# A change to a kernel

A Trainium2 kernel in raw Bass. Each change is traced through the code before it is run; then its result is given, and at the end why.

## The inputs

From the reference program:

~~~python
D_MODEL = 1024
BATCH = 1
SEQ = 256
DEPTH = 1
HEAD_DIM = 64
N_ATTN_HEADS = (D_MODEL // 2) // HEAD_DIM
ATTN_WIDTH = N_ATTN_HEADS * HEAD_DIM
MOBA_BLOCK = 256
MOBA_TOPK = 3
Q_CHUNK = 128
SGU_WIDTH = D_MODEL // 2
N_SGU_GROUPS = 8
SGU_GROUP_DIM = SGU_WIDTH // N_SGU_GROUPS
SGU_CHUNK = 128
D_FF = 4 * D_MODEL
N_MOD = 6
IN_WIDTH = 3 * ATTN_WIDTH + 2 * SGU_WIDTH + 2 * D_MODEL
EPS = 1e-6
_first_inputs = first_inputs
_narrow_inputs = first_inputs
DEPTH_2 = 2
GRID_W = 64
CTX_LEN = 256
MLA_HEADS = 8
Q_LORA = 256
KV_LORA = 128
QK_NOPE = 64
QK_ROPE = 32
V_HEAD = 64
QK_HEAD = QK_NOPE + QK_ROPE
ROPE_BASE = 10000.0
Q_BLOCK = 128
FNET_GROUPS = 4
FNET_GROUP_DIM = 64
FNET_C = FNET_GROUPS * FNET_GROUP_DIM
CONV_C = 256
CONV_W = 31
N_BRANCH = 3
PEER_HEADS = 8
N_KEYS = 128
N_EXPERTS = N_KEYS * N_KEYS
D_KEY = 128
PEER_TOPK = 16
PEER_CHUNK = 128
KV_IN = KV_LORA + QK_ROPE
REST_SPLITS = [Q_LORA, Q_LORA + FNET_C, Q_LORA + FNET_C + 2 * CONV_C]
def setup_inputs(seed=0):
    out = dict(first_inputs(seed))
    for name, value in second_inputs(seed + 1).items():
        if name != "x":
            out[name + "_2"] = value
    return out
def setup_inputs(seed=0):
    import zlib
    import numpy as np
    out = dict(_drawn_inputs(seed))
    spreads = {}
    factors = {'ctx_2': 8.0,
     'c_ctx_2': 8.0,
     'b_mod_2': 8.0,
     'g_norm1_2': 8.0,
     'g_ckv_2': 8.0,
     'w_ukv_2': 4.322,
     'g_cq_2': 8.0,
     'w_uq_2': 8.0,
     'g_qn_2': 8.0,
     'g_kn_2': 8.0,
     'b_dw_2': 8.0,
     'g_cln_2': 8.0,
     'b_cln_2': 8.0,
     'wb_attn_2': 4.219,
     'g_norm2_2': 8.0,
     'w_query_2': 3.843,
     'sub_keys_2': 3.848,
     'u_tab_2': 4.317,
     'v_tab_2': 3.868}
    for name, (base, spread) in spreads.items():
        noise = np.random.default_rng([zlib.crc32(name.encode()), seed]).standard_normal(out[name].shape)
        drawn = base * np.exp(spread * noise) if base else spread * noise
        out[name] = jnp.asarray(drawn.astype(out[name].dtype))
    for name, factor in factors.items():
        out[name] = (out[name] * factor).astype(out[name].dtype)
    return out
~~~

## The kernel

This version passes the check below. Parts that the changes do not touch are left out, as marked.

~~~python
import concourse.bass as bass
from concourse import mybir
from contextlib import ExitStack
P = 128
D = 1024
DT = D // P
SEQ = 256
TALL = 2 * SEQ
EPS = 1e-6
LAYERS = 2
HEADS1, HD1 = 8, 64
SGU_W, SGU_G = 512, 8
FF_T = 4096 // P
MH, QK, NOPE, ROPE, VH = 8, 96, 64, 32, 64
# ... lines 15 to 40 left out
def two_blocks_kernel(nc, A, out):
# ... lines 42 to 45 left out
    MUL, ADD, SUB = ALU.mult, ALU.add, ALU.subtract
    ctx = ExitStack()
    with ctx:
# ... lines 49 to 51 left out
        def sem(name):
            if name not in sems:
                sems[name] = ctx.enter_context(nc.semaphore(name))
            return sems[name]
        X = sb("X", [P, DT, TALL])
        H = sb("H", [P, DT, TALL])
# ... lines 58 to 71 left out
        cond2 = sb("cond2", [P, DT, 2])
        mod1 = sb("mod1", [P, 48])
        mod2 = sb("mod2", [P, LAYERS, 48, 2])
        onecol = sb("onecol", [P, 31])
# ... lines 76 to 78 left out
        stat = sb("stat", [P, 4, 16])
# ... lines 80 to 90 left out
        def view(at, *shape, dt=None, parts=P):
            n = 1
            for s in shape:
                n *= s
            words = n if dt is None else (n + 1) // 2
            assert at + words <= ARENA
            ap = arena[0:parts, at:at + words]
            if dt is not None:
                ap = ap.bitcast(dt)
            if len(shape) == 2:
                ap = ap.rearrange("p (a b) -> p a b", b=shape[1])
            if len(shape) == 3:
                ap = ap.rearrange("p (a b c) -> p a b c", b=shape[1], c=shape[2])
            if len(shape) == 4:
                ap = ap.rearrange("p (a b c d) -> p a b c d", b=shape[1], c=shape[2], d=shape[3])
            return ap
# ... lines 107 to 120 left out
        sq1 = view(20992, DT, SEQ)
        mask1 = view(23040, 2, SEQ)
# ... lines 123 to 128 stand in the diff
        PT2 = view(10240, 2, 4, SEQ)
        P2 = view(12288, 16, TALL)
# ... lines 131 to 152 left out
        sqx = view(12288, DT, TALL)
# ... lines 154 to 187 left out
        chunks = []
        def chunk(name, src, kt, n):
# ... lines 190 to 233 stand in the diff
                    chunk(("zg", l, j, b), win[:, :, at:at + 512], 8, 512)
                    chunk(("wb", l, j, b), rows(A[wb][l])[:, :, j * 512:(j + 1) * 512], kt, 512)
            for j in range(2):
                chunk(("out2", l, j), rows(A["w_out_2"][l])[:, :, j * 512:(j + 1) * 512], 8, 512)
            for j in range(2):
                chunk(("wq", l, j), rows(A["w_query_2"][l])[:, :, j * 512:(j + 1) * 512], 8, 512)
        chunk_at = {c[0]: i for i, c in enumerate(chunks)}
# ... lines 241 to 244 left out
        TILES = [(l, t) for l in range(LAYERS) for t in range(QC[l] // P, TALL // P)]
        def streams(l):
            return range(QC[l] // SEQ, 2)
        ATT = [("a1", None, 0, SEQ)] + [(f"a2{l}{s}", l, s * SEQ, (s + 1) * SEQ) for l in range(LAYERS) for s in streams(l)]
# ... lines 249 to 251 left out
        def _(pe):
# ... lines 253 to 257 left out
            def bank(name, routing=False):
                b = NA + turns[1] % 2 if routing else turns[0] % NA
                turns[routing] += 1
                group[name] = [None, b]
                newest[0] = name
                if uses[b]:
                    pe.wait_ge(sem(f"bank_free{b}"), uses[b])
                uses[b] += 1
                return ps[:, b, :]
            def full(last, name=None):
                group[name or newest[0]][0] = fulls[0]
                fulls[0] += 1
                last.then_inc(sem("psum_full"), 1)
# ... lines 271 to 276 left out
            def acc_mm(o, lhs, rhs):
                n = len(lhs)
                for k in range(n):
                    last = mm(o, lhs[k], rhs[k], start=(k == 0), stop=(k == n - 1))
                return last
            def features(name, w, col, src, kt, c0, c1, m=P, first=False):
                o = bank(name)
                for k in range(kt):
                    if first:
                        h_ready(k)
                    last = mm(o[0:m, 0:c1 - c0], w[:, k, col:col + m], src[:, k, c0:c1], start=(k == 0), stop=(k == kt - 1))
                full(last)
            turned = [0]
            def turn(name, n, j):
                turned[0] += 1
                pe.wait_ge(sem("rows_copied"), turned[0])
                o = ps[:, group[name][1], :]
                for t in range(4):
                    last = pe.transpose(o[:, (4 * j + t) * n:(4 * j + t + 1) * n], yev[0:n, (j % 2) * 512 + t * P:(j % 2) * 512 + (t + 1) * P], ident[0:n, 0:n])
                if j < 11:
                    last.then_inc(sem("rows_turned"), 1)
                else:
                    full(last, name)
            def modulation(name, parts, lhs, n, these=range(12)):
                for j in these:
                    if j == 0:
                        bank(name, True)
                    w = weights((*parts, j))
                    o = bank((name, "rows", j))
                    full(acc_mm(o[0:n, :], lhs, [w[:, k, :] for k in range(8)]))
                    done_with_weights()
                    if j:
                        turn(name, n, j - 1)
# ... lines 310 to 319 stand in the diff
                    pe.wait_ge(sem("squares_added"), summed)
                for k in (0, DT - 1) if summed else range(DT):
                    pe.wait_ge(sem("squares_ready"), DT * norms[0] + k + 1)
                    last = mm(o[:, 0:c1 - c0], ones[:, :], sq[:, k, c0:c1], start=(k == 0), stop=(k == DT - 1))
# ... lines 324 to 330 stand in the diff
                ktiles = nk // P
                for i in range(16 + 5):
                    if i < 16:
                        h, t = i // 2, i % 2
                        lhs, rhs = scores_of(h, t)
                        o = bank((tag, "s", i))
                        full(mm(o[:, 0:nk], lhs, rhs, start=True, stop=True))
                    if 0 <= i - 3 < 16:
                        pe.wait_ge(sem(f"{tag}_probs"), i - 2)
                        o = bank((tag, "t", i - 3))
                        for kt in range(ktiles):
                            last = pe.transpose(o[:, kt * P:(kt + 1) * P], prob[:, i - 3, kt * P:(kt + 1) * P], ident[:, :])
                        full(last)
                    if 0 <= i - 5 < 16 and (i - 5) % 2:
                        h = (i - 5) // 2
                        pe.wait_ge(sem(f"{tag}_probsT"), 2 * h + 2)
# ... lines 347 to 358 stand in the diff
                for t in range(4):
                    if j in (2, 4):
                        if t < 2:
                            o = bank(("in1", j, t))
                            full(acc_mm(o, [H[:, k, X0 + t * P:X0 + (t + 1) * P] for k in range(8)], [w[:, k, :] for k in range(8)]))
# ... lines 364 to 369 stand in the diff
            pe.wait_ge(sem("qkv1_ready"), 10)
            attention("a1", q1, k1, lambda kt: v1[:, kt, :], PT1, P1, 0, SEQ, scores1)
            pe.wait_ge(sem("sgu_ready"), 2)
            for p in range(4):
                o = bank(("sg", p))
                for c in range(2):
                    last = mm(o[:, c * SEQ:(c + 1) * SEQ], vs1[:, c, p * P:(p + 1) * P], wsg1[:, 2 * p:2 * p + 2, :], start=True, stop=True)
                full(last)
            pe.wait_ge(sem("mix1_ready"), 12)
            wa, ws = weights("pa1"), weights("ps1")
            for n in range(DT):
                o = bank(("mg1", n))
                acc_mm(o[:, 0:SEQ], [wa[:, k, n * P:(n + 1) * P] for k in range(4)], [att1[:, k, :] for k in range(4)])
# ... lines 383 to 414 stand in the diff
                for t in range(2):
                    features(("cq", l, t), w, KV_IN + t * P, H, 8, c0, TALL)
                done_with_weights()
                w = weights(("inB", l))
                for t in range(c0 // P, 4):
                    o = bank(("zf", l, t))
                    full(acc_mm(o[:, 0:FN_C], [H[:, k, t * P:(t + 1) * P] for k in range(8)], [w[:, k, :] for k in range(8)]))
                done_with_weights()
                w = weights(("inC", l))
                for t in (0, 2, 1, 3):
                    features(("zc", l, t), w, t * P, H, 8, c0, TALL)
                done_with_weights()
                pe.wait_ge(sem("lat_squares"), 2 * l + 1)
                o = bank(("ss_ckv", l))
                full(mm(o, ones[:, :], lsq[:, 0, :], start=True, stop=True))
                pe.wait_ge(sem("lat_squares"), 2 * l + 2)
                o = bank(("ss_cq", l))
                full(acc_mm(o[:, 0:TALL - c0], [ones[:, :]] * 2, [lsq[:, 1 + k, c0:TALL] for k in range(2)]))
                pe.wait_ge(sem("zf_ready"), 4 if l == 0 else 6)
                for s in streams(l):
                    for c in range(2):
                        o = bank(("dt", l, s, c))
                        full(acc_mm(o, [zft[:, 2 * s + t, c * P:(c + 1) * P] for t in range(2)], [dft[:, t, :] for t in range(2)]))
                for s in streams(l):
                    pe.wait_ge(sem("dft_ready"), 2 * (s + 1) if l == 0 else 6)
                    o = bank(("dc", l, s))
                    for c in range(2):
                        last = acc_mm(o[:, c * SEQ:(c + 1) * SEQ], [dftc[:, 0, :], dftc[:, 1, :]],
                                      [g1f[:, 2 * s + c, 0:SEQ], g1f[:, 2 * s + c, SEQ:512]])
                    full(last)
# ... lines 445 to 447 left out
                for t in range(4):
                    o = bank(("v", l, t))
                    full(mm(o, ckvn[:, t * P:(t + 1) * P], vcols, start=True, stop=True))
                sums = bank(("hsum", l), True)
                for i in range(16 + 1):
                    if i < 16:
                        h = i % 8
                        if i < 8:
                            o = bank(("hp", l, i))
                            full(mm(o[0:NOPE, :], wkv[:, 0, h * P:h * P + NOPE], ckvn[:, :], start=True, stop=True))
# ... lines 458 to 464 left out
                    if i >= 1:
                        k = i - 1
                        a = 0 if k < 8 else c0
                        pe.wait_ge(sem("head_squares"), 16 * l + i)
                        last = mm(sums[0:16, a:TALL], onecol[0:QK, 15 - k:31 - k], hsq[:, k % 3, a:TALL], start=(k == 0), stop=(k == 15))
# ... lines 470 to 477 stand in the diff
                    full(mm(o[0:QK, 0:TALL - a], ident[0:16, k:k + 1].to_broadcast([16, QK]), hrs[:, a:TALL], start=True, stop=True))
                pe.wait_ge(sem("conv_ready"), l + 1)
                o = bank(("cmean", l))
                full(acc_mm(o[:, 0:TALL - c0], [ones[:, :]] * 2, [acc[:, c, c0:TALL] for c in range(2)]))
# ... lines 482 to 485 left out
                o = bank(("cvar", l))
                full(acc_mm(o[:, 0:TALL - c0], [ones[:, :]] * 2, [csq[:, c, c0:TALL] for c in range(2)]))
                for i in range(2, 16 + 4):
                    if i < 16:
                        spread_root(i)
                    if i >= 4 and i % 2 == 0:
                        pair = (i - 4) // 2
                        pe.wait_ge(sem("head_normed"), 16 * l + 2 * pair + 2)
                        o = bank(("hr", l, pair))
                        src = kT if pair < 4 else qT
# ... lines 496 to 503 stand in the diff
                        continue
                    def scores2(h, t):
# ... lines 506 to 509 left out
                for j in range(2):
                    for b, (k0, kt) in enumerate([(0, 4), (4, 2), (6, 2)]):
                        wz = weights(("zg", l, j, b))
                        for t in range(4):
                            features(("zg", l, j, b, t), wz, t * P, H, 8, c0, TALL)
                        done_with_weights()
                        wb = weights(("wb", l, j, b))
                        for t in range(4):
                            o = bank(("br", l, j, b, t))
                            full(acc_mm(o[:, 0:TALL - c0], [wb[:, k, t * P:(t + 1) * P] for k in range(kt)],
# ... lines 520 to 527 left out
                norm(("ss_n2", l), sqx, c0, TALL, summed=3 + l)
                mine = [t for ll, t in TILES if ll == l]
                def hidden(n, tt, first=False):
                    for a in range(2):
                        o = bank(("ht", n, a), True)
# ... lines 533 to 584 left out
                both = [weights(("wq", l, j)) for j in range(2)]
# ... lines 586 to 634 left out
        def _(sp):
            sp.dma_start(vec[:, :], A["vec"]).then_inc(sem("vec_loaded"), 16)
            sp.dma_start(ident[:, :], A["ident"]).then_inc(sem("ident_set"), 16)
# ... lines 638 to 643 left out
            sp.dma_start(X[:, :, SEQ:], A["xT"]).then_inc(sem("x_loaded"), 16)
            sp.dma_start(X[:, :, 0:SEQ], A["ctxT"]).then_inc(sem("ctx_loaded"), 16)
            sp.dma_start(mask1, A["mask"]).then_inc(sem("mask_loaded"), 16)
            sp.dma_start(wsg1, A["wsgT"]).then_inc(sem("wsg_loaded"), 16)
            for p in range(4):
                for a in range(2):
                    sp.dma_start(bsg1[64 * a:64 * a + 64, p, :], A["b_sgu"][0, 2 * p + a:2 * p + a + 1, :].to_broadcast([64, P])).then_inc(sem("bsg_loaded"), 16)
            sp.dma_start(dft[:, :, :], A["dft"]).then_inc(sem("const_loaded"), 16)
            sp.dma_start(dftc[:, :, :], A["dftc"]).then_inc(sem("const_loaded"), 16)
            sp.dma_start(ropet[:, :, :], A["rope"]).then_inc(sem("const_loaded"), 16)
            sp.dma_start(rotm[:, :], A["rotm"]).then_inc(sem("const_loaded"), 16)
            sp.dma_start(gqk[:, :], A["gqk"]).then_inc(sem("const_loaded"), 16)
            sp.dma_start(iota16[:, :], A["iota16"]).then_inc(sem("const_loaded"), 16)
            for i in range(RING, len(chunks)):
                weight(i)
                for l in range(LAYERS):
                    if chunks[i][0] == ("out2", l, 1):
                        sp.wait_ge(sem("heads_ready"), 8 * (l + 1))
                        sp.dma_start(keys, A["keys"][l]).then_inc(sem("keys_loaded"), 16)
# ... lines 663 to 666 left out
        def _(dve):
            chain = [0]
            def link(ins):
                chain[0] += 1
                ins.then_inc(sem("dve_chain"), 1)
                dve.wait_ge(sem("dve_chain"), chain[0])
            root_no = [0]
            def mean_square(name, v, n, m=P, width=TALL):
                p = full_bank(dve, name)
                link(dve.tensor_scalar(out=v, in0=p[0:m, 0:width], scalar1=1.0 / n, scalar2=EPS, op0=MUL, op1=ADD))
                dve.sem_inc(free(name), 1)
                dve.sem_inc(sem("var_ready"), 1)
            def rsqrt(v, r, tmp):
                root_no[0] += 1
                dve.wait_ge(sem("root_ready"), root_no[0])
                link(dve.reciprocal(r, r))
# ... lines 683 to 688 stand in the diff
                mean_square(name, varb[:, c0:c1], D, width=c1 - c0)
                rsqrt(varb[:, c0:c1], rstd[:, c0:c1], H[:, 0, c0:c1])
                for k in range(DT):
                    dve.tensor_tensor(out=H[:, k, c0:c1], in0=X[:, k, c0:c1], in1=rstd[:, c0:c1], op=MUL).then_inc(sem("xn_ready"), 1)
            def attention(tag, prob, nk, scale, mask):
                for i in range(16 + 1):
                    if i < 16:
                        p = full_bank(dve, (tag, "s", i))
                        if mask is not None:
                            link(dve.tensor_tensor(out=p[:, 0:nk], in0=p[:, 0:nk], in1=mask[:, i % 2, :], op=ADD))
                        link(dve.tensor_reduce(out=stat[:, 0, i:i + 1], in_=p[:, 0:nk], axis=AX.X, op=ALU.max))
                        dve.tensor_scalar(out=stat[:, 1, i:i + 1], in0=stat[:, 0, i:i + 1], scalar1=-scale, scalar2=None, op0=MUL).then_inc(sem(f"{tag}_max"), 1)
                    if i >= 1:
                        dve.wait_ge(sem(f"{tag}_exp"), i)
                        link(dve.reciprocal(stat[:, 3, i - 1:i], stat[:, 2, i - 1:i]))
                        dve.tensor_scalar(out=prob[:, i - 1, 0:nk], in0=prob[:, i - 1, 0:nk], scalar1=stat[:, 3, i - 1:i], scalar2=None, op0=MUL).then_inc(sem(f"{tag}_probs"), 1)
            dve.memset(ones[:, :], 1.0).then_inc(sem("ones_set"), 1)
            dve.memset(acts[:, :, :], 0.0)
            link(dve.memset(onecol[:, :], 0.0))
            dve.memset(onecol[:, 15:16], 1.0)
# ... lines 709 to 713 left out
            for i, name in enumerate(("c", "c_ctx_2", "c_2")):
                last = dve.tensor_scalar(out=cond[:, i, :], in0=V(name), scalar1=0.5, scalar2=None, op0=MUL)
# ... lines 716 to 719 left out
            link(dve.scalar_tensor_tensor(out=cond[:, :, :], in0=ct, scalar=1.0, in1=cond[:, :, :], op0=ADD, op1=MUL))
            link(dve.tensor_copy(cond2[:, :, :], cond[:, 1:3, :].rearrange("p a k -> p k a")))
            dve.sem_inc(sem("cond_ready"), 1)
            def modulations1():
                p = full_bank(dve, "mod1")
                link(dve.tensor_tensor(out=mod1[:, :], in0=p[:, 0:48], in1=V("b_ada"), op=ADD))
                dve.sem_inc(free("mod1"), 1)
                gate_norm(gs[:, 0, :, 0], V("g_mix"), mod1[:, 8:16], 0)
                gate_norm(gs[:, 1, :, 0], V("g_ffn"), mod1[:, 32:40], 0)
                link(dve.tensor_scalar(out=half[:, :, 0], in0=mod1[:, 16:24], scalar1=0.5, scalar2=None, op0=MUL))
# ... lines 730 to 735 stand in the diff
            rsqrt(stat[:, 1, 0:2], stat[:, 2, 0:2], stat[:, 3, 0:2])
            for c in range(2):
                last = dve.tensor_scalar(out=vs1[:, c, :], in0=vs1[:, c, :], scalar1=stat[:, 2, c:c + 1], scalar2=None, op0=MUL)
# ... lines 739 to 741 left out
            attention("a1", P1, SEQ, 1.0, mask1)
            dve.wait_ge(sem("bsg_loaded"), 128)
            for p4 in range(4):
                p = full_bank(dve, ("sg", p4))
                for c in range(2):
                    for a in range(2):
                        rr = slice(64 * a, 64 * a + 64)
                        last = dve.scalar_tensor_tensor(out=ysg1[rr, p4, c * P:(c + 1) * P], in0=p[rr, c * SEQ + a * P:c * SEQ + (a + 1) * P],
                                                        scalar=V("g_sgu")[rr, p4:p4 + 1], in1=bsg1[rr, p4, :], op0=MUL, op1=ADD)
                link(last)
                dve.sem_inc(free(("sg", p4)), 1)
                dve.tensor_tensor(out=ysg1[:, p4, :], in0=ysg1[:, p4, :], in1=u1[:, p4, :], op=MUL).then_inc(sem("mix1_ready"), 1)
            dve.wait_ge(sem("gates1"), 16)
            for t in range(DT):
                p = full_bank(dve, ("mg1", t))
                link(dve.scalar_tensor_tensor(out=mt1[:, t % 2, :, :], in0=gate1[:, t, :, :], scalar=1.0,
                                              in1=p.rearrange("p (a b) -> p a b", a=2), op0=ADD, op1=MUL))
# ... lines 759 to 766 stand in the diff
                        last = dve.scalar_tensor_tensor(out=X[:, t, a:b], in0=p[:, a - c0:b - c0], scalar=gate(t, s), in1=X[:, t, a:b], op0=MUL, op1=ADD)
                    link(last)
                    dve.sem_inc(free(name_of(t)), 1)
                    dve.sem_inc(sem("x_ready"), 1)
                    if t >= 2:
                        dve.wait_ge(sem("squares_ready"), DT * norms[0] + t)
                        last = dve.tensor_tensor(out=sq[:, 0, :], in0=sq[:, 0, :], in1=sq[:, t - 1, :], op=ADD)
                        link(last)
                dve.sem_inc(sem("squares_added"), 1)
# ... lines 776 to 782 stand in the diff
                dve.scalar_tensor_tensor(out=X[:, k, SEQ:], in0=X[:, k, SEQ:], scalar=V("g_final")[:, k:k + 1], in1=rstd[:, SEQ:],
                                         op0=MUL, op1=MUL).then_inc(sem("x_ready"), 1)
            norms[0] += 1
            def modulations2(l):
                p = full_bank(dve, ("mod2", l))
                link(dve.tensor_tensor(out=mod2[:, l, :, :], in0=p[:, 0:96].rearrange("p (a b) -> p a b", b=2),
                                       in1=V("b_mod", l).unsqueeze(2).to_broadcast([P, 48, 2]), op=ADD))
                dve.sem_inc(free(("mod2", l)), 1)
            tile_no = 0
            dve.wait_ge(sem("const_loaded"), 16 * 6)
# ... lines 793 to 800 stand in the diff
                dve.tensor_scalar(out=lnh[:, 0:2], in0=V("g_cln", l), scalar1=0.5, scalar2=None, op0=MUL)
                dve.tensor_scalar(out=lnh[:, 2:4], in0=V("b_cln", l), scalar1=0.5, scalar2=None, op0=MUL)
                link(dve.tensor_scalar(out=half[:, :, :], in0=mod2[:, l, 16:24, :], scalar1=0.5, scalar2=None, op0=MUL))
                dve.sem_inc(sem("mod_ready"), 1)
                h_from(("ss_n1", l), 0, TALL)
                dve.wait_ge(sem("pad_clear"), l + 1)
                for c in range(2):
                    dve.wait_ge(sem("glu_parts"), 2 * l + c + 1)
                    s0 = c0 // SEQ
                    src = cth[:, c0:TALL].rearrange("p (s t) -> p s t", t=SEQ)
                    oth = cah[:, c0:TALL].rearrange("p (s t) -> p s t", t=SEQ)
                    link(dve.scalar_tensor_tensor(out=upad[:, c, s0:2, CV_W // 2:CV_W // 2 + SEQ], in0=src, scalar=1.0, in1=oth, op0=ADD, op1=MUL))
# ... lines 813 to 816 left out
                link(dve.scalar_tensor_tensor(out=ckvn, in0=ckv, scalar=V("g_ckv", l), in1=rstd[:, :], op0=MUL, op1=MUL))
                dve.sem_inc(sem("ckvn_ready"), 1)
                rsqrt(cqvar[:, c0:], cqrs[:, c0:], ltmp[:, c0:])
                for t in range(2):
                    last = dve.scalar_tensor_tensor(out=cqn[:, t, c0:], in0=cq[:, t, c0:], scalar=V("g_cq", l)[:, t:t + 1], in1=cqrs[:, c0:], op0=MUL, op1=MUL)
# ... lines 822 to 844 left out
                def rotate(pair):
                    p = full_bank(dve, ("hr", l, pair))[NOPE:QK, :].rearrange("p (e t) -> p e t", e=2)
                    two = [ROPE, 2, SEQ]
                    dst = (kT if pair < 4 else qT)[NOPE:QK, 2 * pair % 8:2 * pair % 8 + 2, SEQ:TALL]
                    tmp = rtmp[NOPE:QK, :].rearrange("p (e t) -> p e t", e=2)
                    dve.tensor_tensor(out=dst, in0=dst, in1=ropet[NOPE:QK, 0, SEQ:].unsqueeze(1).to_broadcast(two), op=MUL)
                    link(dve.tensor_tensor(out=tmp, in0=p, in1=ropet[NOPE:QK, 1, SEQ:].unsqueeze(1).to_broadcast(two), op=MUL))
                    dve.sem_inc(free(("hr", l, pair)), 1)
                    link(dve.tensor_tensor(out=dst, in0=dst, in1=tmp, op=ADD))
# ... lines 854 to 856 left out
                link(dve.tensor_scalar(out=mu[:, c0:], in0=p[:, 0:wq], scalar1=1.0 / CV_C, scalar2=None, op0=MUL))
# ... lines 858 to 865 left out
                for i in range(2, 16 + 4):
# ... lines 867 to 870 left out
                    if i == 4:
                        rsqrt(varb[:, c0:], rstd[:, c0:], mu[:, c0:])
                        link(dve.tensor_tensor(out=acc[:, :, c0:], in0=acc[:, :, c0:], in1=rstd[:, c0:].unsqueeze(1).to_broadcast([P, 2, wq]), op=MUL))
                        dve.sem_inc(sem("ln_ready"), 1)
                    if i == 9:
                        dve.wait_ge(sem("ln_tanh"), l + 1)
                        link(dve.scalar_tensor_tensor(out=br[:, 6:8, c0:], in0=csq[:, :, c0:], scalar=1.0, in1=acc[:, :, c0:], op0=ADD, op1=MUL))
                        dve.sem_inc(sem("conv_done"), 1)
# ... lines 879 to 886 stand in the diff
                        for t in range(4):
                            f = 4 * j + t
                            dve.wait_ge(sem("gates2"), 24 * l + i + 1)
                            p = full_bank(dve, ("br", l, j, b, t))
                            dst = m2[:, f, c0:] if b == 0 else br2[:, i % 2, c0:]
                            link(dve.scalar_tensor_tensor(out=dst, in0=sig2[:, i % 2, c0:], scalar=1.0, in1=p[:, 0:wq], op0=ADD, op1=MUL))
                            dve.sem_inc(free(("br", l, j, b, t)), 1)
                            dve.sem_inc(sem("gates_used"), 1)
                            if b:
                                link(dve.tensor_tensor(out=m2[:, f, c0:], in0=m2[:, f, c0:], in1=br2[:, i % 2, c0:], op=ADD))
# ... lines 897 to 899 left out
                residual(lambda t: ("out2", l, t), lambda t, s: half[:, t, s:s + 1], c0, streams(l), sqx[:, :, c0:])
                h_from(("ss_n2", l), c0, TALL)
# ... lines 902 to 988 left out
                def eight(n, i, it):
                    t0 = n * P + i * SLOTS
                    for j in range(SLOTS):
# ... lines 992 to 996 left out
                        dve.scalar_tensor_tensor(out=Us[:, j, :], in0=ps[:, b:b + 2, :].rearrange("p a b -> p (a b)"), scalar=1.0,
                                                 in1=Us[:, j, :], op0=MUL, op1=MUL, accum_out=dots[:, j:j + 1]).then_inc(sem("dots"), 1)
                        if j % QUAD == QUAD - 1:
# ... lines 1000 to 1003 left out
                            dve.tensor_tensor(out=diag, in0=gel[:, a:a + QUAD], in1=gateT[:, n % 2, bass.ds(it * SLOTS + (i * SLOTS + a), QUAD)],
                                              op=MUL).then_inc(sem("acts"), 1)
# ... lines 1006 to 1011 left out
                for step in STEPS[:-1]:
                    route(tile_no, step)
# ... lines 1014 to 1030 left out
        def _(act):
            link_no = [0]
            def link(ins):
                link_no[0] += 1
                ins.then_inc(sem("act_chain"), 1)
                act.wait_ge(sem("act_chain"), link_no[0])
            def A_(o, i, f=ACT.Copy, **kw):
                return act.activation(o, i, f, **kw)
            def evac(name, o, m=slice(0, P), width=None, f=ACT.Copy, **kw):
# ... lines 1040 to 1050 stand in the diff
                nroot[0] += 1
                act.wait_ge(sem("var_ready"), nroot[0])
                A_(o, v, ACT.Sqrt).then_inc(sem("root_ready"), 1)
            def modulate(which, nh, mod, shift, ss, c0, nmod):
                act.wait_ge(sem("mod_ready"), nmod)
                for k in range(DT):
                    act.wait_ge(sem("xn_ready"), DT * (nh - 1) + k + 1)
                    for s in ss:
                        cs = slice(max(c0, s * SEQ), (s + 1) * SEQ)
                        gi = 0 if mod is mod1 else s
                        bias = mod[:, shift + k:shift + k + 1] if mod is mod1 else mod[:, nmod - 2, shift + k, s:s + 1]
                        last = A_(H[:, k, cs], H[:, k, cs], ACT.Identity, bias=bias, scale=gs[:, which, k, gi:gi + 1])
                    last.then_inc(sem("h_ready"), 1)
            def attention(tag, prob, pt, dst, nk, scale, done):
                kts = nk // P
                for i in range(16 + 5):
                    if i < 16:
                        act.wait_ge(sem(f"{tag}_max"), i + 1)
                        p = full_bank(act, (tag, "s", i))
                        link(A_(prob[:, i, 0:nk], p[:, 0:nk], ACT.Exp, bias=stat[:, 1, i:i + 1], scale=scale, accum_out=stat[:, 2, i:i + 1]))
# ... lines 1071 to 1078 left out
                    if 0 <= i - 5 < 16 and (i - 5) % 2:
                        h = (i - 5) // 2
                        r = slice(64 * (h % 2), 64 * (h % 2) + 64)
# ... lines 1082 to 1091 stand in the diff
                    if j >= 2:
                        act.wait_ge(sem("rows_turned"), 11 * modulations + j - 1)
                    link(evac((name, "rows", j), yev[0:n, (j % 2) * 512:(j % 2 + 1) * 512], m=slice(0, n)))
                    act.sem_inc(free((name, "rows", j)), 1)
                    act.sem_inc(sem("rows_copied"), 1)
            act.wait_ge(sem("cond_half"), 1)
            A_(condt[:, :], cond[:, :, :].rearrange("p a b -> p (a b)"), ACT.Tanh).then_inc(sem("cond_tanh"), 1)
            rows("mod1", 1)
# ... lines 1100 to 1106 stand in the diff
                    if j in (2, 4) and t >= 2:
                        continue
                    name = ("in1", j, t)
# ... lines 1110 to 1124 left out
                    if j < 3:
                        act.sem_inc(sem("qkv1_ready"), 1)
                    if j == 4:
                        link(A_(vsq1[:, t, :], vs1[:, t, :], ACT.Square, accum_out=ssg1[:, t:t + 1]))
                        if t == 1:
                            act.sem_inc(sem("vs_squares"), 1)
# ... lines 1131 to 1147 stand in the diff
            nh = 2
            for l in range(LAYERS):
                c0 = QC[l]
                wq = TALL - c0
                if l == 0:
# ... lines 1153 to 1159 stand in the diff
                A_(lsq[:, 0, :], ckv, ACT.Square).then_inc(sem("lat_squares"), 1)
                act.sem_inc(free(("ckv", l)), 1)
# ... lines 1162 to 1182 left out
                root(varb[:, :], rstd[:, :])
                root(cqvar[:, c0:], cqrs[:, c0:])
# ... lines 1185 to 1194 left out
                for i in range(16):
# ... lines 1196 to 1199 left out
                    if i >= 3:
                        act.wait_ge(sem("squares_summed"), 15 * l + i - 2)
# ... lines 1202 to 1209 stand in the diff
                root(varb[:, c0:], rstd[:, c0:])
                act.wait_ge(sem("ln_ready"), l + 1)
                for c in range(2):
# ... lines 1213 to 1221 stand in the diff
                i = 0
                for j in range(2):
# ... lines 1224 to 1231 left out
                squares(c0, TALL, sqx)
                root(varb[:, c0:], rstd[:, c0:])
                nh += 1
                modulate(1, nh, mod2, 24, streams(l), c0, 2 + l)
                mine = [t for ll, t in TILES if ll == l]
                s4 = sc.rearrange("p (h q) k -> p h q k", q=2)
                def route(n, step):
                    if step == "residue":
# ... lines 1240 to 1243 left out
                    elif step in ("scores 0", "scores 1"):
                        act.wait_ge(sem("hs_ready"), n + 1)
                        a = int(step[-1])
# ... lines 1247 to 1303 left out
        @block.gpsimd
        def _(pool):
# ... lines 1306 to 1311 stand in the diff
                for e in (0, SEQ + CV_W // 2):
                    last = pool.memset(upad[:, :, :, e:e + CV_W // 2], 0.0)
                last.then_inc(sem("pad_clear"), 1)
                for tt in [t for ll, t in TILES if ll == l]:
# ... lines 1316 to 1318 left out
                    def gather(table, dst, used, arrived, it, c):
                        pool.wait_ge(sem(used), it * SEG + (t0 + QUAD * (c + 1)))
                        pool.sem_inc(sem("pool_paced"), 1)
                        for j in range(QUAD):
                            s = QUAD * (c % 2) + j
                            off = bass.IndirectOffsetOnAxis(idl[:, c % 4, j:j + 1], 0)
                            pool.indirect_dma_start(dst[:, s, :], None, table, off).then_inc(sem(f"{arrived}{s}"), 16)
# ... lines 1326 to 1329 left out
                    def sixteen(it, last_one):
                        for c in range(4):
                            if not (last_one and c == 3):
                                indices(it, c + 1)
                                gather(A["u_tab"], Us, "dots", "u_arrived", it, c + 1)
                            gather(A["v_tab"], Vs, "outputs", "v_arrived", it, c)
                    pool.wait_ge(sem("idx_ready"), n + 1)
                    indices(0, 0)
                    gather(A["u_tab"], Us, "dots", "u_arrived", 0, 0)
# ... lines 1339 to 1343 left out
def kernel(**inputs):
# ... lines 1345 to 1371 left out
    both = np.concatenate([np.cos(w), np.sin(w)], axis=1)
# ... lines 1373 to 1394 left out
    A = {}
    for name, a in arrays.items():
        A[name] = nc.dram_tensor(f"in_{name}", a.shape, mybir.dt.from_np(a.dtype), kind="ExternalInput").ap()
# ... lines 1398 to 1402 left out
~~~

## The check

Each version is built for the chip and then run in the instruction-level simulator with its race detector on. The run must end, and the outputs must be finite and agree with the reference within bounds. A version can fail by a data race, a semaphore race, a deadlock, NaN or inf, wrong values, a read of memory that it has not written, or a refusal by the build. The simulator fills memory that was never written with NaN and refuses most reads of bytes that still belong to an earlier tile.

## Change 1, to the kernel above

~~~diff
--- before.py
+++ after.py
@@ -123,6 +123,9 @@
         mt1 = view(23552, 2, 2, SEQ)
         ff1 = view(0, FF_T, SEQ)
         ssg1 = stat[:, 0, 0:2]
+        modw = view(24576, 2, 4, 512)
+        def products(b, s):
+            return H[:, 4 * b + 2 * s:4 * b + 2 * s + 2, 0:SEQ]
         kT = view(0, MH, TALL, parts=QK)
         qT = view(4096, MH, TALL, parts=QK)
         vtok = view(8192, 4, 512)
@@ -190,44 +193,31 @@
             chunks.append((name, src, kt, n))
         def rows(ap):
             return ap.rearrange("(k p) n -> p k n", p=P)
-        ahead = {"n1": [(0, 0)], "merge": [(0, 4)], "n2": [(0, 5)], "n3": [(0, j) for j in range(6, 12)],
-                 ("n1", 0): [(1, 0)], "projected": [(1, 1), (1, 2), (1, 3)]}
-        for n, i in enumerate((4, 9, 14)):
-            ahead["a1", i] = [(0, 1 + n)]
-            ahead["norm", i] = [(1, 4 + n)]
-        ahead["a200", 4], ahead["a200", 9], ahead["a200", 14] = [(1, 7)], [(1, 8)], [(1, 9)]
-        ahead["a201", 6], ahead["a201", 13] = [(1, 10)], [(1, 11)]
-        def chunks_ahead(*steps):
-            for step in steps:
-                for l, j in ahead.get(step, ()):
-                    chunk(("mod", l, j), rows(A["w_mod_2"][l])[:, :, j * 512:(j + 1) * 512], 8, 512)
+        ahead = {"n3": [23]}
+        for j in range(8):
+            ahead["in1", j + 1] = [j]
+            ahead["ffb", j] = [15 + j]
+            if j:
+                ahead["ffa", j] = [7 + j]
         for j in range(12):
             chunk(("ada", j), rows(A["w_ada"][0])[:, :, j * 512:(j + 1) * 512], 8, 512)
-        chunks_ahead("n1")
         for j in range(9):
             chunk(("in1", j), rows(A["w_in"][0])[:, :, j * 512:(j + 1) * 512], 8, 512)
-        chunks_ahead(*[("a1", i) for i in range(21)])
         chunk("pa1", rows(A["w_proj_attn"][0]), 4, 1024)
         chunk("ps1", rows(A["w_proj_sgu"][0]), 4, 1024)
-        chunks_ahead("merge")
         for j in range(2):
             chunk(("out1", j), rows(A["w_out"][0])[:, :, j * 512:(j + 1) * 512], 8, 512)
-        chunks_ahead("n2")
         for j in range(8):
             chunk(("ffa", j), rows(A["w_ff1"][0])[:, :, j * 512:(j + 1) * 512], 8, 512)
         for j in range(8):
             chunk(("ffb", j), rows(A["w_ff2"][0])[:, :, j * P:(j + 1) * P], 32, P)
-        chunks_ahead("n3")
         for l in range(LAYERS):
-            chunks_ahead(("n1", l))
             win = rows(A["w_in_2"][l])
             chunk(("inA", l), win[:, :, 0:COL_ZF], 8, COL_ZF)
             chunk(("inB", l), win[:, :, COL_ZF:COL_ZC], 8, FN_C)
             chunk(("inC", l), win[:, :, COL_ZC:COL_ZG], 8, 512)
             chunk(("ukv", l), rows(A["w_ukv_2"][l]), 1, MH * P)
             chunk(("uq", l), rows(A["w_uq_2"][l]), 2, MH * QK)
-            if l == 0:
-                chunks_ahead("projected", *[("norm", i) for i in range(20)], *[(f"a20{s}", i) for s in range(2) for i in range(21)])
             for j in range(2):
                 for b, (wb, kt) in enumerate([("wb_attn_2", 4), ("wb_fnet_2", 2), ("wb_conv_2", 2)]):
                     at = COL_ZG + b * D + j * 512
@@ -310,10 +300,20 @@
                     if j == 11:
                         turn(name, n, 11)
             def run_ahead(step):
-                for l, j in ahead.get(step, ()):
-                    modulation(("mod2", l), ("mod", l), [cond2[:, k, :] for k in range(8)], 2, [j])
+                for m in ahead.get(step, ()):
+                    l, j = m // 12, m % 12
+                    name = ("mod2", l)
+                    if j == 0:
+                        bank(name, True)
+                    pe.wait_ge(sem("products_ready"), m + 1)
+                    o = bank((name, "rows", j))
+                    full(acc_mm(o[0:2, :], [onecol[:, 15 - s:17 - s] for s in range(2)], [products(m % 2, s) for s in range(2)]))
+                    if j:
+                        turn(name, 2, j - 1)
+                    if j == 11:
+                        turn(name, 2, 11)
             norms, made = [0], [0]
-            def norm(name, sq, c0, c1, summed=False, step=None):
+            def norm(name, sq, c0, c1, summed=False):
                 o = bank(name)
                 last = None
                 if summed:
@@ -324,7 +324,6 @@
                 full(last)
                 norms[0] += 1
                 made[0] += 1
-                run_ahead(step)
             def h_ready(k):
                 pe.wait_ge(sem("h_ready"), DT * (made[0] - 1) + k + 1)
             def attention(tag, q, k, v, pt, prob, qcols, nk, scores_of):
@@ -347,12 +346,11 @@
                         o = bank((tag, "o", h))
                         full(acc_mm(o[:, 0:SEQ], [v(kt)[:, (h // 2) * P:(h // 2 + 1) * P] for kt in range(ktiles)],
                                     [pt[:, h % 2, kt, :] for kt in range(ktiles)]))
-                    run_ahead((tag, i))
             pe.wait_ge(sem("ones_set"), 1)
             pe.wait_ge(sem("cond_ready"), 1)
             pe.wait_ge(sem("ident_set"), 16)
             modulation("mod1", ("ada",), [cond[:, 0, k:k + 1] for k in range(8)], 1)
-            norm("ss_n1", sq1, 0, SEQ, step="n1")
+            norm("ss_n1", sq1, 0, SEQ)
             X0 = SEQ
             for j in range(9):
                 w = weights(("in1", j))
@@ -364,6 +362,7 @@
                     else:
                         features(("in1", j, t), w, t * P, H, 8, X0, TALL, first=(j + t == 0))
                 done_with_weights()
+                run_ahead(("in1", j))
             def scores1(h, t):
                 r = slice((h % 2) * HD1, (h % 2) * HD1 + HD1)
                 return q1[r, h // 2, t * P:(t + 1) * P], k1[r, h // 2, :]
@@ -383,32 +382,34 @@
                 full(acc_mm(o[:, SEQ:], [ws[:, k, n * P:(n + 1) * P] for k in range(4)], [ysg1[:, k, :] for k in range(4)]))
             done_with_weights()
             done_with_weights()
-            run_ahead("merge")
             pe.wait_ge(sem("merged1"), DT)
             for j in range(2):
                 w = weights(("out1", j))
                 for t in range(4):
                     features(("out1", 4 * j + t), w, t * P, mrg1, 8, 0, SEQ)
                 done_with_weights()
-            norm("ss_n2", sq1, 0, SEQ, summed=1, step="n2")
+            norm("ss_n2", sq1, 0, SEQ, summed=1)
             for j in range(8):
                 w = weights(("ffa", j))
                 for t in range(4):
                     features(("ffa", 4 * j + t), w, t * P, H, 8, X0, TALL, first=(j + t == 0))
                 done_with_weights()
+                run_ahead(("ffa", j))
             pe.wait_ge(sem("ff_ready"), FF_T)
             for n in range(DT):
                 w = weights(("ffb", n))
                 features(("ffb", n), w, 0, ff1, FF_T, 0, SEQ)
                 done_with_weights()
-            norm("ss_n3", sq1, 0, SEQ, summed=2, step="n3")
+                run_ahead(("ffb", n))
+            norm("ss_n3", sq1, 0, SEQ, summed=2)
             made[0] -= 1
+            run_ahead("n3")
             pe.wait_ge(sem("const_loaded"), 16 * 6)
             pe.wait_ge(sem("sel_ready"), 1)
             tile_no = 0
             for l in range(LAYERS):
                 c0 = QC[l]
-                norm(("ss_n1", l), sqx, 0, TALL, step=("n1", l))
+                norm(("ss_n1", l), sqx, 0, TALL)
                 w = weights(("inA", l))
                 features(("ckv", l), w, 0, H, 8, 0, TALL, first=True)
                 features(("kr", l), w, NOPE, H, 8, 0, TALL, m=QK)
@@ -470,8 +471,6 @@
                         if k < 15:
                             last.then_inc(sem("squares_summed"), 1)
                 full(last, ("hsum", l))
-                if l == 0:
-                    run_ahead("projected")
                 def spread_root(k):
                     a = 0 if k < 8 else c0
                     o = bank(("hb", l, k))
@@ -496,8 +495,6 @@
                         for e in range(2):
                             last = mm(o[0:QK, e * SEQ:(e + 1) * SEQ], rotm[:, :], src[:, (2 * pair + e) % 8, SEQ:TALL], start=True, stop=True)
                         full(last)
-                    if l == 0:
-                        run_ahead(("norm", i))
                 pe.wait_ge(sem("heads_ready"), 8 * (l + 1))
                 for tag, al, q0, nk in ATT:
                     if al != l:
@@ -683,6 +680,22 @@
                 link(dve.scalar_tensor_tensor(out=tmp, in0=r, scalar=-0.5, in1=r, op0=MUL, op1=MUL))
                 link(dve.tensor_tensor(out=tmp, in0=tmp, in1=v, op=MUL))
                 link(dve.scalar_tensor_tensor(out=r, in0=tmp, scalar=1.5, in1=r, op0=ADD, op1=MUL))
+            def multiply(m):
+                if m >= 2:
+                    dve.wait_ge(sem("rows_copied"), 12 + m - 1)
+                for k in range(DT):
+                    if k % 4 == 0:
+                        dve.wait_ge(sem(f"modw_arrived{k // 4}"), 16 * (m + 1))
+                    w = modw[:, k // 4, k % 4, :].rearrange("p (a b) -> p a b", b=SEQ)
+                    for s in range(2):
+                        if k == 0:
+                            last = dve.tensor_scalar(out=products(m % 2, s), in0=w, scalar1=cond2[:, k, s:s + 1], scalar2=None, op0=MUL)
+                        else:
+                            last = dve.scalar_tensor_tensor(out=products(m % 2, s), in0=w, scalar=cond2[:, k, s:s + 1], in1=products(m % 2, s), op0=MUL, op1=ADD)
+                    link(last)
+                    if k % 4 == 3:
+                        dve.sem_inc(sem("modw_used"), 1)
+                dve.sem_inc(sem("products_ready"), 1)
             def gate_norm(dst, gvec, scale, s):
                 dve.scalar_tensor_tensor(out=dst, in0=scale, scalar=1.0, in1=gvec, op0=ADD, op1=MUL)
             def h_from(name, c0, c1):
@@ -730,6 +743,8 @@
                 dve.sem_inc(sem("mod_ready"), 1)
             modulations1()
             h_from("ss_n1", SEQ, TALL)
+            for m in range(8):
+                multiply(m)
             dve.wait_ge(sem("vs_squares"), 1)
             link(dve.tensor_scalar(out=stat[:, 1, 0:2], in0=ssg1, scalar1=1.0 / SGU_W, scalar2=EPS, op0=MUL, op1=ADD))
             dve.sem_inc(sem("var_ready"), 1)
@@ -759,8 +774,9 @@
                 dve.sem_inc(free(("mg1", t)), 1)
                 dve.tensor_tensor(out=mrg1[:, t, :], in0=mt1[:, t % 2, 0, :], in1=mt1[:, t % 2, 1, :], op=ADD).then_inc(sem("merged1"), 1)
             norms = [1]
-            def residual(name_of, gate, c0, ss, sq):
+            def residual(name_of, gate, c0, ss, sq, before=lambda t: None):
                 for t in range(DT):
+                    before(t)
                     p = full_bank(dve, name_of(t))
                     for s in ss:
                         a, b = s * SEQ, (s + 1) * SEQ
@@ -776,7 +792,9 @@
                 norms[0] += 1
             residual(lambda t: ("out1", t), lambda t, s: half[:, t, 0:1], SEQ, [1], sq1)
             h_from("ss_n2", SEQ, TALL)
-            residual(lambda t: ("ffb", t), lambda t, s: mod1[:, 40 + t:41 + t], SEQ, [1], sq1)
+            for m in range(8, 16):
+                multiply(m)
+            residual(lambda t: ("ffb", t), lambda t, s: mod1[:, 40 + t:41 + t], SEQ, [1], sq1, lambda t: multiply(16 + t))
             mean_square("ss_n3", varb[:, SEQ:], D, width=SEQ)
             rsqrt(varb[:, SEQ:], rstd[:, SEQ:], H[:, 0, SEQ:])
             for k in range(DT):
@@ -793,8 +811,7 @@
             for l in range(LAYERS):
                 c0 = QC[l]
                 wq = TALL - c0
-                if l == 0:
-                    modulations2(l)
+                modulations2(l)
                 for s in range(2):
                     gate_norm(gs[:, 0, :, s], V("g_norm1", l), mod2[:, l, 8:16, s], s)
                     gate_norm(gs[:, 1, :, s], V("g_norm2", l), mod2[:, l, 32:40, s], s)
@@ -879,8 +896,6 @@
                 for tag, al, q0, nk in ATT:
                     if al == l:
                         attention(tag, P2, nk, QK ** -0.5, None)
-                if l + 1 < LAYERS:
-                    modulations2(l + 1)
                 i = 0
                 for j in range(2):
                     for b in range(3):
@@ -1040,11 +1055,12 @@
                 p = full_bank(act, name)
                 return A_(o, p[m, 0:width] if width else p[m, :], f, **kw)
             xs = [0]
-            def squares(c0, c1, dst):
+            def squares(c0, c1, dst, step=None):
                 for k in range(DT):
                     if xs[0]:
                         act.wait_ge(sem("x_ready"), DT * (xs[0] - 1) + k + 1)
                     A_(dst[:, k, c0:c1] if dst is sqx else dst[:, k, :], X[:, k, c0:c1], ACT.Square).then_inc(sem("squares_ready"), 1)
+                    run_ahead((step, k))
                 xs[0] += 1
             nroot = [0]
             def root(v, o):
@@ -1082,10 +1098,9 @@
                         link(evac((tag, "o", h), dst(h)[r], m=r, width=SEQ))
                         act.sem_inc(free((tag, "o", h)), 1)
                         act.sem_inc(sem(done), 1)
-                    run_ahead((tag, i))
             def run_ahead(step):
-                for l, j in ahead.get(step, ()):
-                    rows(("mod2", l), 2, [j])
+                for m in ahead.get(step, ()):
+                    rows(("mod2", m // 12), 2, [m % 12])
             def rows(name, n, these=range(12)):
                 for j in these:
                     modulations = 0 if name == "mod1" else 1 + name[1]
@@ -1100,7 +1115,6 @@
             act.wait_ge(sem("x_loaded"), 16)
             squares(SEQ, TALL, sq1)
             root(varb[:, SEQ:], rstd[:, SEQ:])
-            run_ahead("n1")
             modulate(0, 1, mod1, 0, [1], SEQ, 1)
             for j in range(9):
                 for t in range(4):
@@ -1131,17 +1145,18 @@
                             root(stat[:, 1, 0:2], stat[:, 2, 0:2])
                     if j > 4:
                         act.sem_inc(sem("gates1"), 1)
+                run_ahead(("in1", j))
             attention("a1", P1, PT1, lambda h: att1[:, h // 2, :], SEQ, 1.0, "mix1_ready")
-            run_ahead("merge")
             squares(SEQ, TALL, sq1)
             root(varb[:, SEQ:], rstd[:, SEQ:])
-            run_ahead("n2")
             modulate(1, 2, mod1, 24, [1], SEQ, 1)
             for t in range(FF_T):
                 link(evac(("ffa", t), ff1[:, t, :], width=SEQ, f=ACT.Relu))
                 act.sem_inc(free(("ffa", t)), 1)
                 A_(ff1[:, t, :], ff1[:, t, :], ACT.Square).then_inc(sem("ff_ready"), 1)
-            squares(SEQ, TALL, sq1)
+                if t % 4 == 3:
+                    run_ahead(("ffa", t // 4))
+            squares(SEQ, TALL, sq1, "ffb")
             root(varb[:, SEQ:], rstd[:, SEQ:])
             run_ahead("n3")
             tile_no = 0
@@ -1153,7 +1168,6 @@
                     act.wait_ge(sem("ctx_loaded"), 16)
                 squares(0, TALL, sqx)
                 root(varb[:, :], rstd[:, :])
-                run_ahead(("n1", l))
                 nh += 1
                 modulate(0, nh, mod2, 0, [0, 1], 0, 2 + l)
                 link(evac(("ckv", l), ckv))
@@ -1202,8 +1216,6 @@
                     link(A_(hsq[m, i % 3, a:], p[m, 0:TALL - a], ACT.Square))
                     act.sem_inc(free(("hp", l, i)), 1)
                     act.sem_inc(sem("head_squares"), 1)
-                if l == 0:
-                    run_ahead("projected")
                 root(hvar, hrs)
                 act.wait_ge(sem("centred"), l + 1)
                 A_(csq[:, :, c0:], acc[:, :, c0:], ACT.Square).then_inc(sem("conv_squares"), 1)
@@ -1213,9 +1225,6 @@
                     last = A_(acc[:, c, c0:], acc[:, c, c0:], ACT.Identity, scale=lnh[:, c:c + 1], bias=lnh[:, 2 + c:3 + c])
                 link(last)
                 A_(csq[:, :, c0:], acc[:, :, c0:], ACT.Tanh).then_inc(sem("ln_tanh"), 1)
-                if l == 0:
-                    for i in range(2, 16 + 4):
-                        run_ahead(("norm", i))
                 for tag, al, q0, nk in ATT:
                     if al == l:
                         attention(tag, P2, PT2, lambda h: br[:, h // 2, q0:q0 + SEQ], nk, QK ** -0.5, "att_ready")
@@ -1306,6 +1315,12 @@
             pool.wait_ge(sem("wsg_loaded"), 16)
             pool.affine_select(out=wsg1, in_=wsg1, compare_op=ALU.is_ge, fill=0.0, base=0,
                                pattern=[[0, SGU_G], [1, P]], channel_multiplier=-1).then_inc(sem("sgu_ready"), 1)
+            for m in range(12 * LAYERS):
+                for e in range(2):
+                    if m:
+                        pool.wait_ge(sem("modw_used"), 2 * m + e - 1)
+                    src = A["w_mod_2"][m // 12].rearrange("(k p) n -> p k n", p=P)
+                    pool.dma_start(modw[:, e, :, :], src[:, 4 * e:4 * e + 4, m % 12 * 512:(m % 12 + 1) * 512]).then_inc(sem(f"modw_arrived{e}"), 16)
             tile_no = 0
             for l in range(LAYERS):
                 pool.wait_ge(sem("h_ready"), DT * (3 + 2 * l))
~~~

### Trace

1. Hunks in order.
 - Views: adds `modw` at arena words 24576 to 28672, and `products(b, s)`, two k-rows of `H` in columns 0:256.
 - Chunks: drops all `("mod", l, j)` ring chunks; the new `ahead` keys modulation number m (0 to 23) to in1 1..8, ffa 1..7, ffb 0..7 and n3.
 - PE: `run_ahead` waits `products_ready` and does two matmuls with `onecol`. `norm` loses `step`; the old calls go, and new ones follow in1, ffa, ffb and n3.
 - DVE: `multiply(m)` waits `rows_copied` and `modw_arrived`, writes `H`, increments `modw_used` and `products_ready`. It is called for 0..7 after the first `h_from`, 8..15 after the second, and 16..23 inside `residual`. `modulations2(l)` moves to the head of each layer.
 - ACT: `run_ahead` copies one row group per m; old calls removed, new ones placed in the in1, ffa and ffb loops.
 - Pool: 48 DMAs into `modw`.

2. Key lists. `ahead["in1", j + 1] = [j]` gives in1 1→0 up to in1 8→7. `ffa` 1..7 gives 8..14, `ffb` 0..7 gives 15..22, n3 gives 23. All 24 occur once, ascending. PE and ACT use the same keys, except that ACT reaches ffb through `run_ahead((step, k))` in `squares`. With `step=None` that key is absent, so the other `squares` calls are unaffected.

3. Arithmetic and operands. With s=0, `onecol[:, 15:17]` is (1, 0); with s=1, `onecol[:, 14:16]` is (0, 1). Accumulating both therefore puts condition 0 in row 0 and condition 1 in row 1. Output is 2 partitions by 512 fp32, one bank, which the Trainium skill's PSUM page allows. The moving operand `products` has 2 x 256 = 512 columns. The DVE operands are SBUF with a `[P, 1]` scalar from `cond2`, whose copy is linked before. These are legal.

4. Does `H[:, :, 0:SEQ]` carry other data then? Block 1 uses `X0 = SEQ` to TALL, and the `rsqrt` temporary is `H[:, 0, SEQ:]`. The first full-width write is layer 0's `h_from(("ss_n1", l), 0, TALL)`. It waits for a PSUM group that PE issues after `run_ahead("n3")`, and that skill's TensorE page has matmuls start and complete in program order. Closed.

5. `modw` handshake. Pool waits `2 * m + e - 1`. For m=1, e=0 that is 1, the release of half 0 of m=0; for e=1 it is 2; for m=23, e=1 it is 46. Each half has its own arrival semaphore, with at most one DMA in flight on it. DVE waits 16 * (m + 1). The counts agree. `mt1` ends at 23552 + 1024 = 24576, so `modw` starts just past it. `ARENA` and several other views are in left-out lines, so no total can be formed.

6. `products` reuse. `multiply(m)` with m >= 2 waits `rows_copied` at `12 + m - 1`. mod1 contributes 12, and the copy for m-2 is number 12 + (m - 1). That copy follows the PE group which read `products((m-2) % 2)`. The reuse is therefore safe, but it makes DVE depend on ACT's progress through its loop. Where is ACT at that time?

7. DVE order: `h_from("ss_n1", SEQ, TALL)`, then `multiply(0)` to `multiply(7)`, then `dve.wait_ge(sem("vs_squares"), 1)`, the `stat` operation and `dve.sem_inc(sem("var_ready"), 1)`. The `var_ready` increments so far are one from the `mean_square` of ss_n1, then this one as the second.

8. ACT order in the in1 loop: for each j, the four t trips, then `run_ahead(("in1", j))`. At j=4, t=1 it does `act.sem_inc(sem("vs_squares"), 1)`. The next source line, 1131, shown at the head of the diff's hunk, is `root(stat[:, 1, 0:2], stat[:, 2, 0:2])`, at the same indentation inside `if t == 1`. `root` raises `nroot` to 2 and does `act.wait_ge(sem("var_ready"), nroot[0])`. ACT therefore stops inside j=4, before that iteration's `run_ahead`, until DVE has passed all eight multiplications.

9. Counts there. When ACT enters j=4, it has run `run_ahead` for j=1, 2, 3, that is m=0, 1, 2. `rows_copied` is 12 + 3 = 15.
 - `multiply(2)` needs 13: met.
 - `multiply(3)` needs 14: met.
 - `multiply(4)` needs 15: met.
 - `multiply(5)` needs 12 + 5 - 1 = 16: this is the copy of m=3, which ACT makes only after j=4.
 
 DVE stops at `multiply(5)` with `var_ready` at 1; ACT stops in `root` wanting 2.

10. Can anything else raise either semaphore? `rows_copied` is incremented in ACT's `rows` only. `var_ready` is raised by DVE, which is in order and stopped earlier in its program. The printed DVE code holds no `var_ready` increment between the first norm and the `stat` one. PE can run on to in1 j=4 and produce m=3, but ACT does not copy it. The cycle is closed on every schedule.

11. Remaining place: `modulations2(1)` moved past layer 0. Routing banks alternate through `turns[1] % 2`: mod1 takes NA+0, mod2 of layer 0 NA+1, mod2 of layer 1 NA+0, hsum NA+1. In layer 0, `hidden` then takes both parities with `bank(("ht", n, a), True)`, and the one on NA+0 needs the layer 1 group freed. Only `modulations2(1)` frees it, and DVE now reaches that after all of layer 0's tile work, which needs PE. The call sites of `hidden` are left out, but this looks like a second cycle, met much later.

12. Weighing. The data paths, the `modw` handshake and the sums hold in the printed code. The wait in `multiply(5)` against ACT's `root` at in1 j=4 is certain and comes first; the routing bank hold is of the same kind. The forecast is a deadlock early in block 1, with DVE waiting for `rows_copied` 16 and ACT for `var_ready` 2.

Verdict before the run: it deadlocks (chance of passing: 3 in 100).

### Result

The version deadlocked.

~~~text
DeadlockException: Deadlock detected!
simulate(): machine quiescent with 14 timeline(s) still parked — deadlock:
  Core 0: DVE waits for ACT, ACT waits for DVE.
  The program has branches, so an instruction said to be still to come may never run.
  Core 0: DVE is stuck at I-9739 (EventSemaphore, just before kernel.py:692): rows_copied (Sem107) is 15 and must be >= 16. ACT I-16508 (EventSemaphore, just before kernel.py:1053) would add 1, but comes 4 instructions after I-16502, where ACT is stuck; 20 more instructions would add to it.
  Core 0: ACT is stuck at I-16502 (Activation, kernel.py:1053): var_ready (Sem181) is 1 and must be >= 2. DVE I-9831 (EventSemaphore, just before kernel.py:679) would add 1, but comes 61 instructions after I-9739, where DVE is stuck; 14 more instructions would add to it.
  Core 0: PL is stuck at I-19996 (DMACopy, kernel.py:1323): modw_used (Sem185) is 10 and must be >= 11. DVE I-9752 (EventSemaphore, just before kernel.py:694) would add 1, but comes 9 instructions after I-9739, where DVE is stuck; 37 mo
~~~

## Trying a fix

Steps 7 to 9 found it: DVE wants `rows_copied` 16 in `multiply(5)`; ACT's `root` wants `var_ready` 2. PL's `modw_used` 10 follows; the message is cut there. `multiply(5)` must follow that increment. Step 11's bank hold needs `modulations2(1)` before layer 0's `hidden`.

~~~diff
--- before.py
+++ after.py
@@ -744,9 +744,11 @@
             modulations1()
             h_from("ss_n1", SEQ, TALL)
-            for m in range(8):
+            for m in range(5):
                 multiply(m)
             dve.wait_ge(sem("vs_squares"), 1)
             link(dve.tensor_scalar(out=stat[:, 1, 0:2], in0=ssg1, scalar1=1.0 / SGU_W, scalar2=EPS, op0=MUL, op1=ADD))
             dve.sem_inc(sem("var_ready"), 1)
+            for m in range(5, 8):
+                multiply(m)
             rsqrt(stat[:, 1, 0:2], stat[:, 2, 0:2], stat[:, 3, 0:2])
             for c in range(2):
@@ -812,5 +814,7 @@
                 c0 = QC[l]
                 wq = TALL - c0
-                modulations2(l)
+                if l == 0:
+                    modulations2(0)
+                    modulations2(1)
                 for s in range(2):
                     gate_norm(gs[:, 0, :, s], V("g_norm1", l), mod2[:, l, 8:16, s], s)
~~~

`multiply(4)` needs `rows_copied` 15, reached before in1 j=4. `var_ready` 2 then frees ACT, whose copies of m=3, 4 and 5 release `multiply(5)` to `multiply(7)`. Both mod2 groups finish before layer 0, so `modulations2(1)` can free its routing bank there. The ffa and ffb counts close as well. The main remaining risk is `modw` meeting a left-out view or exceeding `ARENA`; success is more likely than not. Chance of passing: 77 in 100.

The patched version passed the check.

The run confirms that stopping after five multiplications breaks the block 1 cycle; the patched version was not run on a chip. The patch cures it, keeping the DVE products and Pool loads, and gives up doing `multiply(5)` to `multiply(7)` ahead of the `vs_squares` wait, and `modulations2(1)` at the head of layer 1. The `modulations2` hunk was not tested alone. Step 11's bank hold, which the text before the patch takes as certain, rests on left-out calls of `hidden`, so it is likely and not shown.

## Why change 1 failed

The rule comes from the code: two in-order programs, each waiting for an increment that stands behind the other's wait, never move. Before the change, PE made the mod2 rows from ring weights and `cond2`, so DVE had no multiplication that waited for ACT's copies. A like rule likely holds for the routing banks: a group has to be freed before its engine reaches work that needs the bank's next user. The old `modulations2(l + 1)` after layer 0's attention supplied that.

The Trainium skill's PSUM page calls ScalarE and VectorE queues strict FIFO, and its page on debugging hangs lists unsatisfiable waits as a cause, so a chip would hang too; not run.

The trace in hindsight. The forecast was right. Steps 8 and 9 decided it, and the message confirms their values. Step 8 rested on a line at the edge of a hunk; the message puts ACT in `root`, with `var_ready` at 1 and 2 wanted, as that reading has it.

Step 11 named a second cycle over the routing banks, with the `hidden` call sites left out. The failing run stopped earlier and does not settle it. The patched version frees both layers' banks ahead of layer 0's work, so it does not have that hold, and its pass does not show whether the hold was real. Step 5 left the arena total open; the build accepted it, and the patched version passed with `modw` where the change put it.

To carry over. When a change puts a loop on one engine that waits for copies made by another engine, count how many copies the second engine makes before its next wait on something the first engine signals only after that loop.
